# A change to a kernel

A Trainium2 kernel in Tile. Each change is traced through the code before it is run; then its result is given, and at the end why.

## The inputs

From the reference program:

~~~python
D_MODEL = 1024
BATCH = 1
SEQ = 256
DEPTH = 2
CHUNK = 64
N_META = 16
CONV_WIDTH = 31
POOL_WINDOWS = (2, 4, 8, 16)
N_POOL_GROUPS = len(POOL_WINDOWS)
POOL_GROUP = D_MODEL // N_POOL_GROUPS
D_FF = 2816
N_EXPERTS = 8
TOP_K = 2
D_FF_EXPERT = 3584
N_MIX_A = (DEPTH + 1) // 2
N_MIX_B = DEPTH // 2
N_DENSE = (DEPTH + 1) // 2
N_MOE = DEPTH // 2
RMS_EPS = 1e-6
LN_EPS = 1e-5
DEPTH_2 = 1
HEAD_DIM = 64
NSA_HEADS = 8
NSA_KV_GROUPS = 2
NSA_HPG = NSA_HEADS // NSA_KV_GROUPS
NSA_WIDTH = NSA_HEADS * HEAD_DIM
NSA_KV_WIDTH = NSA_KV_GROUPS * HEAD_DIM
CMP_LEN = 32
CMP_STRIDE = 16
CMP_HIDDEN = 2 * HEAD_DIM
SLC_BLOCK = 64
SLC_TOPN = 16
WINDOW = 512
MOBA_HEADS = 8
MOBA_WIDTH = MOBA_HEADS * HEAD_DIM
MOBA_BLOCK = 256
MOBA_TOPK = 3
TOTAL_HEADS = NSA_HEADS + MOBA_HEADS
Q_CHUNK = 32
COL_WIDTHS = (NSA_WIDTH, 6 * NSA_KV_WIDTH, 3 * NSA_HEADS, NSA_WIDTH, 3 * MOBA_WIDTH, MOBA_WIDTH, 2 * D_MODEL)
DEPTH_3 = 1
LRU_W = 256
LRU_BLOCKS = 4
LRU_BLOCK_W = LRU_W // LRU_BLOCKS
def setup_inputs(seed=0):
    out = dict(first_inputs(seed))
    for name, value in second_inputs(seed + 1).items():
        if name != "x":
            out[name + "_2"] = value
    for name, value in third_inputs(seed + 2).items():
        if name != "x":
            out[name + "_3"] = value
    return out
def setup_inputs(seed=0):
    import zlib
    import numpy as np
    out = dict(_drawn_inputs(seed))
    spreads = {}
    factors = {'cmp_pe_k_2': 8.0,
     'norm_mix_g_3': 5.151,
     'lru_ba_3': 26.22,
     'lru_bx_3': 8.0,
     'mlstm_ig_b_3': 64.0,
     'norm_ffn_g_3': 5.549,
     'final_norm_g_3': 7.673}
    for name, (base, spread) in spreads.items():
        noise = np.random.default_rng([zlib.crc32(name.encode()), seed]).standard_normal(out[name].shape)
        drawn = base * np.exp(spread * noise) if base else spread * noise
        out[name] = __import__('jax').numpy.asarray(drawn.astype(out[name].dtype))
    for name, factor in factors.items():
        out[name] = (out[name] * factor).astype(out[name].dtype)
    return out
~~~

## The kernel

This version passes the check below. Parts that the changes do not touch are left out, as marked.

~~~python
from contextlib import ExitStack
import concourse.bass as bass
import concourse.tile as tile
from concourse import mybir
F32 = mybir.dt.float32
F32R = mybir.dt.float32r
I32 = mybir.dt.int32
AF = mybir.ActivationFunctionType
OP = mybir.AluOpType
AX = mybir.AxisListType
PSUM = bass.MemoryType.PSUM
P = 128
D = 1024
KC = D // P
SEQ = 256
NMETA = 16
T0 = SEQ + NMETA
TAPS = 31
FF = 2816
NE = 8
FE = 3584
HD = 64
BIG = 1e30
def f(x):
    return x.bitcast(F32)
class Kit:
    def __init__(self, ctx, tc):
# ... lines 28 to 34 stand in the diff
        nc = self.nc
        jp = self.const.tile([P, P], F32, name="jp")
        nc.gpsimd.iota(jp, pattern=[[1, P]], base=0, channel_multiplier=-1,
                       allow_small_or_imprecise_dtypes=True)
        self.ident = self.const.tile([P, P], F32, name="ident")
        nc.vector.tensor_scalar(self.ident, jp, 0.0, None, op0=OP.is_equal)
        self.identr = self.const.tile([P, P], F32R, name="identr")
        nc.vector.tensor_copy(self.identr, self.ident)
        self.upper = self.const.tile([P, P], F32, name="upper")
        nc.vector.tensor_scalar(self.upper, jp, 0.0, None, op0=OP.is_gt)
        self.jp = jp
        self.slots = self.const.tile([P, 2 * P], F32, name="slots")
        nc.gpsimd.iota(self.slots, pattern=[[1, 2 * P]], base=0, channel_multiplier=0,
                       allow_small_or_imprecise_dtypes=True)
        self.mean_w = self.const.tile([P, P], F32, name="mean_w")
        nc.vector.memset(self.mean_w, 1.0 / D)
        self.ones = self.const.tile([P, P], F32, name="ones")
        nc.vector.memset(self.ones, 1.0)
        self.eps = self.const.tile([P, 2], F32, name="eps")
        nc.vector.memset(self.eps[:, 0:1], 1e-6)
        nc.vector.memset(self.eps[:, 1:2], 1e-5)
    def mm_tile(self, shape, name="mm"):
        self.turn = 1 - self.turn if self.wide else 0
        return self.ps.tile(shape, F32, tag=("mm", "sc")[self.turn], name=name, bufs=2)
    def sc_tile(self, shape, name="sc"):
        return self.ps.tile(shape, F32, tag="sc", name=name, bufs=2)
    def acc_tile(self, shape, name="acc"):
        return self.ps.tile(shape, F32, tag="acc", name=name, bufs=2)
    def tp_tile(self, shape, dt=F32, name="tp"):
        return self.ps.tile(shape, dt, tag="tp", name=name, bufs=2)
    def stream(self, parts, key=None, turn=False):
        raw = self.pre.pop(key, None) if key is not None else None
        return self.parts_of(self.load(parts) if raw is None else raw, turn)
    def load(self, parts):
        nc = self.nc
        if not isinstance(parts, (list, tuple)):
            parts = [parts]
        if parts[0].shape[1] == KC:
# ... lines 73 to 79 stand in the diff
                nc.sync.dma_start(raw[:, :, at:at + v.shape[2]], v)
                at += v.shape[2]
            else:
                nc.sync.dma_start(raw[:, at:at + v.shape[1], :], v)
                at += v.shape[1]
        return raw
    def parts_of(self, raw, turn=False):
        nc = self.nc
        _, a, n = raw.shape
        hi = self.hip.tile([P, a, n], F32R, tag="whi", name="whi")
        lo = self.lop.tile([P, a, n], F32R, tag="wlo", name="wlo")
        if turn:
            for y in range(2):
                r, h, l = (t[:, :, y * P:(y + 1) * P].rearrange("p a (x d) -> p a x d", x=2) if t is raw else
                           t.rearrange("p a (x y d) -> p a x y d", x=2, y=2)[:, :, :, y, :]
                           for t in (raw, hi, lo))
                nc.scalar.copy(h, r)
                nc.vector.tensor_sub(l, r, f(h))
            return hi, lo
        step = -(-a // self.pieces)
        for k in range(0, a, step):
            ks = slice(k, min(k + step, a))
            nc.scalar.copy(hi[:, ks, :], raw[:, ks, :])
            nc.vector.tensor_sub(lo[:, ks, :], raw[:, ks, :], f(hi[:, ks, :]))
        return hi, lo
    def mm3(self, out, lhi, llo, rhi, rlo, start, stop):
        mm = self.nc.tensor.matmul
        mm(out, lhi, rhi, start=start, stop=False)
        mm(out, lhi, rlo, start=False, stop=False)
        mm(out, llo, rhi, start=False, stop=stop)
    def split(self, hi, lo, src):
        self.nc.scalar.copy(hi, src)
# ... lines 112 to 117 left out
    def load_vectors(self, name, queue, groups):
# ... lines 119 to 121 left out
        at = 0
        with self.tc.tile_pool(name=name + "r", bufs=1, reuse_waits="tile") as pool:
# ... lines 124 to 126 left out
            for names, ap in groups:
                for k, n in enumerate(names):
# ... lines 129 to 150 left out
    def warm(self, func, after, square=False):
# ... lines 152 to 187 left out
        ps = self.tp_tile([P, 2, P])
        self.nc.tensor.matmul(ps, self.ones, d, start=True, stop=True)
# ... lines 190 to 199 left out
        whi, wlo = w
# ... lines 201 to 209 left out
        ps = [self.mm_tile([P, n], name=f"pr{i}") for i in range(2)]
        done = 0
        for whi, wlo in ws:
# ... lines 213 to 228 left out
        ps = [[(self.mm_tile if i else self.acc_tile)([P, 512], name=f"po{i}{h}") for h in range(2)]
              for i in range(2)]
# ... lines 231 to 244 left out
def first_dense(K, I, xT, r1):
    tc, nc = K.tc, K.nc
    with ExitStack() as s0:
        main = s0.enter_context(tc.tile_pool(name="l0", bufs=1, reuse_waits="tile"))
# ... lines 249 to 251 left out
        with ExitStack() as s1:
            inp = s1.enter_context(tc.tile_pool(name="inp", bufs=1, reuse_waits="tile"))
# ... lines 254 to 275 left out
        with tc.tile_pool(name="conv", bufs=1, reuse_waits="tile") as cv:
            conformer(K, I, cv, uhi, ulo, r)
        r = main.tile([P, T0], F32, name="r2")
        with tc.tile_pool(name="ffn0", bufs=1, reuse_waits="tile") as fp:
# ... lines 280 to 320 left out
def conformer(K, I, cv, uhi, ulo, r):
# ... lines 322 to 359 left out
    for t in range(4):
# ... lines 361 to 363 left out
        def ev_g(j, ps):
            sg = cv.tile([P, T0], F32, name="sg", bufs=2)
            nc.vector.tensor_mul(sg, ps, r)
            nc.scalar.activation(sg, sg, AF.Sigmoid, bias=K.v("b_g", 2 * t + j))
            sig[j] = sg
# ... lines 369 to 393 left out
    ps = K.mm_tile([P, T0])
# ... lines 395 to 398 left out
    for i in range(c):
        nc.vector.tensor_sub(y[:, i, :], y[:, i, :], m0)
        K.add_square(cv, ss, y[:, i, :], i, tag="sg")
# ... lines 402 to 406 left out
    K.add_square(cv, ss, y[:, c, :], c, tag="sg")
# ... lines 408 to 420 left out
def gate_up_cols(K, pool, wg_of, wu_of, uhi, ulo, r, hhi, hlo, n):
    nc = K.nc
    for t in range(FF // 256):
        wg = K.stream(wg_of(t))
        wu = K.stream(wu_of(t))
        sg = {}
        def ev_g(j, ps):
# ... lines 428 to 433 left out
            sg[j] = s
        def ev_u(j, ps):
            h = pool.tile([P, n], F32, name="hid", bufs=2)
            nc.vector.tensor_mul(h, ps, sg[j])
# ... lines 438 to 442 left out
def first_pool(K, I, xT, r):
    tc, nc = K.tc, K.nc
    with ExitStack() as s0:
        pp = s0.enter_context(tc.tile_pool(name="pool", bufs=1, reuse_waits="tile"))
        whi, wlo = K.stream(I["pool_w_group"][0].rearrange("g (k p) n -> p (g k) n", p=P))
        hi = pp.tile([P, KC, SEQ], F32R, name="plhi")
        lo = pp.tile([P, KC, SEQ], F32R, name="pllo")
        xg, cur = {}, {}
# ... lines 451 to 455 left out
        for g in (3, 2, 1, 0):
            eng = nc.gpsimd if g >= 2 else nc.vector
            for j in range(2):
                (nc.gpsimd if g == 3 else nc.vector).tensor_mul(xg[g][:, j, :], xg[g][:, j, :], r)
            w, cur[g], step = 2 << g, xg[g], 1
            while step < w:
                nxt = pp.tile([P, 2, T0], F32, name=f"pw{g}", bufs=2)
                eng.tensor_add(nxt[:, :, 2 * step - 1:], cur[g][:, :, 2 * step - 1:],
                               cur[g][:, :, step - 1:T0 - step])
                cur[g], step = nxt, 2 * step
        for g in (1, 0, 2, 3):
            cs = slice(2 * g, 2 * g + 2)
            d = pp.tile([P, 2, SEQ], F32, name="pd", bufs=2)
            nc.vector.scalar_tensor_tensor(d, cur[g][:, :, NMETA:], 0.5 / (1 << g), xg[g][:, :, NMETA:],
                                           op0=OP.mult, op1=OP.subtract)
            K.split(hi[:, cs, :], lo[:, cs, :], d)
            for j in range(2):
                c = 2 * g + j
                ps = K.mm_tile([P, SEQ])
                s = slice(j * P, (j + 1) * P)
                for k in range(2):
                    K.mm3(ps, whi[:, 2 * g + k, s], wlo[:, 2 * g + k, s], hi[:, 2 * g + k, :],
                          lo[:, 2 * g + k, :], k == 0, k == 1)
                nc.vector.scalar_tensor_tensor(xT[:, c, NMETA:], ps, K.v("pool_scale", c), xT[:, c, NMETA:],
                                               op0=OP.mult, op1=OP.add)
class Moe:
    def __init__(self, K, I, pool, h3T, row, wr, g, i8, slots):
        self.K, self.I, self.pool, self.row = K, I, pool, row
        tc, nc = K.tc, K.nc
        self.comb = pool.tile([P, 2, NE], F32, name="comb")
        self.slot = pool.tile([P, 2, NE], F32, name="slot")
        self.rms = pool.tile([P, 2], F32, name="rms")
# ... lines 488 to 494 stand in the diff
            for i in range(2):
                for c in range(KC):
                    nc.tensor.matmul(pl[:, i, :], h3T[:, c, i * P:(i + 1) * P], wr[:, c, :],
                                     start=c == 0, stop=c == KC - 1)
            L, m, oh = self.choose(tmp, pl, i8)
            sq = tmp.tile([P, 2, 2], F32, name="sq")
            for i in range(2):
                for h in range(2):
                    ns = slice(h * 512, (h + 1) * 512)
                    tp = K.tp_tile([P, 512])
                    for q in range(4):
                        nc.tensor.transpose(tp[:, q * P:(q + 1) * P],
                                            h3T[:, 4 * h + q, i * P:(i + 1) * P], K.ident)
                    nc.scalar.copy(row[:, i, ns], tp)
                    xr = tmp.tile([P, 512], F32, name="xr", bufs=2)
                    nc.gpsimd.tensor_mul(xr, row[:, i, ns], g[:, ns])
                    K.split(self.xhi[:, i, ns], self.xlo[:, i, ns], xr)
            for i in range(2):
                for h in range(2):
                    junk = tmp.tile([P, 512], F32, name="xr", bufs=2)
                    nc.scalar.activation(junk, row[:, i, h * 512:(h + 1) * 512], AF.Square,
                                         accum_out=sq[:, i, h:h + 1])
            nc.vector.tensor_add(self.rms, sq[:, :, 0], sq[:, :, 1])
            nc.scalar.activation(self.rms, self.rms, AF.Sqrt, bias=K.eps[:, 0:1], scale=1.0 / D)
            nc.vector.reciprocal(self.rms, self.rms)
            self.m, self.oh = m, oh
    def choose(self, tmp, pl, i8):
        K = self.K
        nc = K.nc
        L = tmp.tile([P, 2, NE], F32, name="L")
        nc.vector.tensor_copy(L, pl)
        m = self.pool.tile([P, 2, 2], F32, name="m")
        ix = tmp.tile([P, 2, 2], F32, name="ix")
        oh = [self.pool.tile([P, 2, NE], F32, name=f"oh{k}") for k in range(2)]
        L2 = tmp.tile([P, 2, NE], F32, name="L2")
        t = tmp.tile([P, 2, NE], F32, name="t")
        cur = L
        for k in range(2):
            nc.vector.tensor_reduce(m[:, k, :], cur, axis=AX.X, op=OP.max)
            mb = m[:, k, :][:, :, None].to_broadcast([P, 2, NE])
            nc.vector.tensor_tensor(t, cur, mb, op=OP.is_lt)
            nc.vector.scalar_tensor_tensor(t, t, float(2 * NE), i8, op0=OP.mult, op1=OP.add)
            nc.vector.tensor_reduce(ix[:, k, :], t, axis=AX.X, op=OP.min)
            nc.vector.tensor_tensor(oh[k], i8, ix[:, k, :][:, :, None].to_broadcast([P, 2, NE]),
                                    op=OP.is_equal)
            if k == 0:
                nc.vector.scalar_tensor_tensor(L2, oh[0], -3e38, L, op0=OP.mult, op1=OP.add)
                cur = L2
        M = tmp.tile([P, 2, NE], F32, name="M")
        nc.vector.tensor_add(M, oh[0], oh[1])
        pp = K.mm_tile([P, 2, NE])
        nc.tensor.matmul(pp[:, 0, :], K.upper, M[:, 0, :], start=True, stop=True)
        nc.tensor.matmul(pp[:, 1, :], K.ones, M[:, 0, :], start=True, stop=False)
        nc.tensor.matmul(pp[:, 1, :], K.upper, M[:, 1, :], start=False, stop=True)
        nc.vector.tensor_scalar(t, M, 1.0, -4.0 * SEQ, op0=OP.subtract, op1=OP.mult)
        nc.vector.tensor_add(self.slot, pp[:, 0:2, :], t)
        mx = tmp.tile([P, 1], F32, name="mx")
        pc = K.mm_tile([P, NE])
        for i in range(2):
            nc.tensor.matmul(pc, K.ones, M[:, i, :], start=i == 0, stop=i == 1)
        nc.vector.tensor_reduce(mx, pc, axis=AX.X, op=OP.max)
        nc.vector.tensor_copy(self.over, mx[0:1, :])
        return L, m, oh
    def combine(self):
        nc, tmp, m, oh = self.K.nc, self.pool, self.m, self.oh
        e = tmp.tile([P, 2, 3], F32, name="e")
        t = tmp.tile([P, 2, NE], F32, name="tc")
        nc.vector.tensor_sub(e[:, :, 0], m[:, 1, :], m[:, 0, :])
        nc.vector.tensor_mul(e[:, :, 0], e[:, :, 0], self.rms)
        nc.scalar.activation(e[:, :, 0], e[:, :, 0], AF.Exp)
        nc.vector.tensor_scalar(e[:, :, 2], e[:, :, 0], 1.0, None, op0=OP.add)
        nc.vector.reciprocal(e[:, :, 1], e[:, :, 2])
        nc.vector.tensor_mul(e[:, :, 2], e[:, :, 0], e[:, :, 1])
        nc.vector.tensor_mul(self.comb, oh[0], e[:, :, 1][:, :, None].to_broadcast([P, 2, NE]))
        nc.vector.tensor_mul(t, oh[1], e[:, :, 2][:, :, None].to_broadcast([P, 2, NE]))
        nc.vector.tensor_add(self.comb, self.comb, t)
    def pair(self, pool, e0, base):
        K = self.K
# ... lines 573 to 580 stand in the diff
                                        self.slot[:, i, e0 + j:e0 + j + 1], None, op0=OP.is_equal)
        for c0 in range(0, KC, 2):
            for src, dst, eng in ((self.xhi, gh, nc.scalar.copy), (self.xlo, gl, nc.vector.tensor_copy)):
                ps = K.tp_tile([P, 2, 2 * P])
                for c in range(2):
                    cs = slice((c0 + c) * P, (c0 + c + 1) * P)
                    for i in range(2):
                        nc.tensor.matmul(ps[:, c, :], src[:, i, cs], sel[:, i, :], start=i == 0, stop=i == 1)
                eng(dst[:, c0:c0 + 2, :], ps)
        rp = K.tp_tile([P, 2])
        rs = pool.tile([P, 2], F32, name="rs", bufs=2)
        for j in range(2):
            for i in range(2):
                nc.tensor.matmul(rp[:, j:j + 1], f(sel[:, i, j * P:(j + 1) * P]), self.rms[:, i:i + 1],
                                 start=i == 0, stop=i == 1)
        nc.vector.tensor_copy(rs, rp)
        tp = K.tp_tile([P, 2, SEQ], F32R)
        for j in range(2):
            for i in range(2):
                nc.tensor.transpose(tp[:, j, i * P:(i + 1) * P], sel[:, i, j * P:(j + 1) * P], K.identr)
        nc.vector.tensor_copy(selT, f(tp))
        return gh, gl, selT, rs
    def expert(self, pool, e, j, gathered):
        K, I = self.K, self.I
        nc = K.nc
        gh, gl, selT, rs = gathered
        r = rs[:, j:j + 1]
        js = slice(j * P, (j + 1) * P)
        WG, WU, WD = (view(I[n][0, e]) for n in ("moe_w_gate", "moe_w_up", "moe_w_down"))
        NB = FE // 512
        py = [K.acc_tile([P, 512], name=f"py{h}") for h in range(2)]
        down = None
# ... lines 613 to 623 left out
        for b in range(NB):
            bs = slice(b * 512, (b + 1) * 512)
            pgu = []
            for W in (WG, WU):
                ps = K.mm_tile([P, 512])
                for k0 in (0, 4):
                    whi, wlo = K.stream(W[:, k0:k0 + 4, bs])
                    for k in range(4):
                        K.mm3(ps, gh[:, k0 + k, js], gl[:, k0 + k, js], whi[:, k, :], wlo[:, k, :],
                              k0 + k == 0, k0 + k == KC - 1)
                pgu.append(ps)
            sg = pool.tile([P, 512], F32, name="msg", bufs=2)
            nc.scalar.activation(sg, pgu[0], AF.Silu, scale=r)
            nc.vector.scalar_tensor_tensor(sg, pgu[1], r, sg, op0=OP.mult, op1=OP.mult)
            K.pieces = 1
            if down is not None:
                run_down(down)
            tp = K.tp_tile([P, 512])
            for q in range(4):
                nc.tensor.transpose(tp[:, q * P:(q + 1) * P], sg[:, q * P:(q + 1) * P], K.ident)
            hh = pool.tile([P, 512], F32R, name="mhh", bufs=2)
            hl = pool.tile([P, 512], F32R, name="mhl", bufs=2)
            K.split(hh, hl, tp)
            down = (b, hh, hl)
        run_down(down)
        for h in range(2):
            ns = slice(h * 512, (h + 1) * 512)
            yh = pool.tile([P, 512], F32R, name="yh", bufs=1)
            yl = pool.tile([P, 512], F32R, name="yl", bufs=1)
            K.split(yh, yl, py[h])
            for i in range(2):
                ts = slice(i * P, (i + 1) * P)
                ps = K.tp_tile([P, 512])
                nc.tensor.matmul(ps, selT[:, j, ts], yh, start=True, stop=False)
                nc.tensor.matmul(ps, selT[:, j, ts], yl, start=False, stop=True)
# ... lines 659 to 673 stand in the diff
    wr = pool.tile([P, KC, NE], F32, name="wr")
    nc.scalar.dma_start(wr, view(I["moe_w_router"][0]))
    for c in range(KC):
        nc.vector.tensor_scalar(wr[:, c, :], wr[:, c, :], K.v("ffn1", c), None, op0=OP.mult)
    i8 = pool.tile([P, 2, NE], F32, name="i8")
    nc.gpsimd.iota(i8, pattern=[[0, 2], [1, NE]], base=0, channel_multiplier=0,
                   allow_small_or_imprecise_dtypes=True)
    return wr, K.row_bcast(pool, I["ffn_norm_g"][1], "gffn"), i8
def first_moe(K, I, h3T, row, router, routed, ahead, cap=P):
    tc, nc = K.tc, K.nc
    with ExitStack() as s0:
        pool = s0.enter_context(tc.tile_pool(name="moe", bufs=1, reuse_waits="tile"))
        moe = Moe(K, I, pool, h3T, row, *router, K.slots)
        routed()
        with tc.tile_pool(name="moe_a", bufs=1, reuse_waits="tile") as work:
            moe.run(work, 0)
        ahead()
# ... lines 691 to 697 stand in the diff
def second_loads(I):
    W = view(I["w_in_2"][0])
    return [[W[:, :, 0:128], W[:, :, 256:384]], [W[:, :, 128:256], W[:, :, 384:512]],
            W[:, :, 512:768], [W[:, :, 768:896], W[:, :, 1024:1152]]]
def second_block(K, I, x, rows):
    tc, nc = K.tc, K.nc
    W = view(I["w_in_2"][0])
    sl = slopes()
    with ExitStack() as s0:
        b2 = s0.enter_context(tc.tile_pool(name="b2", bufs=1, reuse_waits="tile"))
        uhi = b2.tile([P, KC, SEQ], F32R, tag="big0", name="uhi")
        ulo = b2.tile([P, KC, SEQ], F32R, tag="big1", name="ulo")
        first = second_loads(I)
        w = K.stream(first[0], "b20", turn=True)
        K.gain_turn(uhi, ulo, x, "fpre2")
        st = {n: b2.tile([P, 2], F32, name=f"st_{n}") for n in ("r1", "r2", "s", "t")}
        g = K.rows["gfin_row"]
        for i in range(2):
            junk = b2.tile([P, D], F32, tag="y0", name="junk")
            nc.scalar.activation(junk, x[:, i, :], AF.Square, accum_out=st["r1"][:, i:i + 1])
        for i in range(2):
            nc.vector.tensor_mul(x[:, i, :], x[:, i, :], g)
            junk = b2.tile([P, D], F32, tag="y0", name="junk")
            nc.scalar.activation(junk, x[:, i, :], AF.Square, accum_out=st["r2"][:, i:i + 1])
        nc.scalar.activation(st["r1"], st["r1"], AF.Sqrt, bias=K.eps[:, 0:1], scale=1.0 / D)
        nc.vector.reciprocal(st["r1"], st["r1"])
        nc.vector.tensor_mul(st["t"], st["r1"], st["r1"])
        nc.vector.tensor_mul(st["r2"], st["r2"], st["t"])
        nc.scalar.activation(st["r2"], st["r2"], AF.Sqrt, bias=K.eps[:, 0:1], scale=1.0 / D)
        K.warm(AF.Exp, st["r2"])
        nc.vector.reciprocal(st["r2"], st["r2"])
        s = st["s"]
# ... lines 730 to 741 left out
                w = K.stream(first[1], "b21", turn=True)
            K.proj_cols(w, uhi, ulo, SEQ, lambda j, ps: nc.vector.tensor_mul(qa[:, 2 * t + j, :], ps, sb8))
        kv = b2.tile([P, 2, SEQ], F32, tag="kb", name="kv")
        K.proj_cols(K.stream(first[2], "b22", turn=True), uhi, ulo, SEQ,
                    lambda j, ps: nc.vector.tensor_mul(kv[:, j, :], ps, sb))
        kT = b2.tile([P, 2, SEQ], F32, name="kT")
        K.proj_cols(K.stream(first[3], "b23"), uhi, ulo, SEQ,
                    lambda j, ps: nc.vector.tensor_mul(kT[:, j, :], ps, sb))
        dm = b2.tile([P, 3 * P], F32, name="dm")
        nc.gpsimd.iota(dm[:, P:], pattern=[[-1, SEQ]], base=P, channel_multiplier=1,
                       allow_small_or_imprecise_dtypes=True)
        nc.gpsimd.affine_select(out=dm[:, P:], in_=dm[:, P:], pattern=[[-1, SEQ]], base=P,
                                channel_multiplier=1, compare_op=OP.is_ge, fill=BIG)
        nc.gpsimd.tensor_copy(dm[:, 0:P], dm[:, 2 * P:])
        vr = b2.tile([P, 2, 2, 2, 3 * HD], F32, tag="vr", name="vr")
        nc.gpsimd.memset(vr, 0.0)
        K.proj_rows([K.stream([W[:, :, 896:1024], W[:, :, 1152:1280]])], uhi, ulo,
                    lambda i, ps: nc.scalar.activation(
                        vr[:, i, :, :, HD:2 * HD], ps.rearrange("p (b g d) -> p b g d", b=2, g=2), AF.Copy,
                        scale=s[:, i:i + 1]))
        K.wide = False
        gates = b2.tile([P, 2, 24], F32, name="gates")
        def ev_gate(j, ps):
            gt = b2.tile([24, SEQ], F32, name="gt")
            nc.vector.tensor_mul(gt, ps[0:24], sb[0:24])
            nc.scalar.activation(gt, gt, AF.Tanh, scale=0.5)
            tp = K.tp_tile([P, 2, 24])
            for i in range(2):
                nc.tensor.transpose(tp[:, i, :], gt[:, i * P:(i + 1) * P], K.ident[0:24, 0:24])
            nc.vector.tensor_scalar(gates, tp, 1.0, 0.5, op0=OP.add, op1=OP.mult)
        K.proj_cols(K.stream(W[:, :, 1280:1304]), uhi, ulo, SEQ, ev_gate, width=24)
        kc = b2.tile([P, 2, 15], F32, name="kc")
        vblk = b2.tile([P, 8, HD], F32, name="vblk")
# ... lines 775 to 781 stand in the diff
                for c in range(4 * b + 2 * t, 4 * b + 2 * t + 2):
                    th = b2.tile([P, SEQ], F32, tag="m", name="th", bufs=2)
                    nc.scalar.activation(th, z[:, c, :], AF.Tanh, scale=0.5)
                    nc.vector.scalar_tensor_tensor(z[:, c, :], th, 1.0, z[:, c, :], op0=OP.add, op1=OP.mult)
        ya = b2.tile([P, 2, 4, SEQ], F32R, tag="y0", name="ya")
        ys = [[ya[:, 0], ya[:, 1]]]
        def out_gated(b, c, po):
            y = b2.tile([P, SEQ], F32, tag="m", name="y", bufs=2)
            nc.vector.scalar_tensor_tensor(y, po, 0.5, z[:, 4 * b + c, :], op0=OP.mult, op1=OP.mult)
            K.split(ys[b][0][:, c, :], ys[b][1][:, c, :], y)
        def nsa(c):
            po = K.acc_tile([P, SEQ], name=f"pa{c}")
            gs = slice(c // 2 * HD, c // 2 * HD + HD)
            for b in range(2):
                attend(K, b2, dm, po, [sl[4 * c], sl[4 * c + 2]],
                       lambda j: (qa[gs, 2 * c % 4 + j, :], kT[gs, b, :]),
                       lambda j, i: vr[:, i, b, c // 2, HD - j * HD:3 * HD - j * HD],
                       gates[:, :, 8 + 8 * b + 2 * c:10 + 8 * b + 2 * c], b == 0, False)
            nc.tensor.matmul(po, vblk[:, 2 * c:2 * c + 2, :], ptc, start=False, stop=True)
            return po
        po = nsa(0)
        gated(1304, 0)
        out_gated(0, 0, po)
        for c in range(1, 4):
            out_gated(0, c, nsa(c))
        qb = b2.tile([P, 4, SEQ], F32, name="qb")
        kb = b2.tile([P, 4, SEQ], F32, tag="kb", name="kb")
        for t in range(2):
            cols(1816 + 256 * t, lambda j: qb[:, 2 * t + j, :], sb8)
            cols(2328 + 256 * t, lambda j: kb[:, 2 * t + j, :], sb)
        vb = b2.tile([P, 2, 4, 3 * HD], F32, name="vb")
        nc.gpsimd.memset(vb, 0.0)
        def ev_vb(i, ps):
            pv = ps.rearrange("p (c j d) -> p c j d", c=4, j=2)
            for j in range(2):
                nc.scalar.activation(vb[:, i, :, 2 * j * HD:(2 * j + 1) * HD], pv[:, :, j, :], AF.Copy,
                                     scale=s[:, i:i + 1])
        rows_of(K, W, 2840, uhi, ulo, ev_vb)
        gated(3352, 1)
        ys.append([b2.tile([P, 4, SEQ], F32R, tag=t, name=f"yb{t}") for t in ("qa", "vr")])
        for c in range(4):
            po = K.acc_tile([P, SEQ], name=f"pb{c}")
            attend(K, b2, dm, po, [sl[4 * c + 1], sl[4 * c + 3]],
# ... lines 825 to 831 stand in the diff
                for c in range(2 * t, 2 * t + 2):
                    nc.scalar.activation(sg[b][:, c, :], sg[b][:, c, :], AF.Tanh, scale=0.5)
        mhi = b2.tile([P, KC, SEQ], F32R, tag="big0", name="mhi")
        mlo = b2.tile([P, KC, SEQ], F32R, tag="big1", name="mlo")
        for b, n in enumerate(("w_branch_a_2", "w_branch_b_2")):
            for t in range(2):
                whi, wlo = K.stream(view(I[n][0])[:, :, t * 512:(t + 1) * 512])
                for j in range(4):
                    c = 4 * t + j
                    cs = slice(j * P, (j + 1) * P)
                    ps = K.mm_tile([P, SEQ])
                    for k in range(4):
                        K.mm3(ps, whi[:, k, cs], wlo[:, k, cs], ys[b][0][:, k, :], ys[b][1][:, k, :],
                              k == 0, k == 3)
                    nc.vector.scalar_tensor_tensor(sg[b][:, c, :], sg[b][:, c, :], 1.0, ps,
                                                   op0=OP.add, op1=OP.mult)
                    if b:
                        nc.vector.tensor_add(sg[1][:, c, :], sg[0][:, c, :], sg[1][:, c, :])
                        K.split(mhi[:, c, :], mlo[:, c, :], sg[1][:, c, :])
        K.wide = True
        g = K.row_bcast(rows, I["norm_post_2"][0], "g")
        K.warm(AF.Sqrt, sg[1][:, 0, :], square=True)
        rs = b2.tile([P, 2, 3], F32, name="rso")
        r = b2.tile([P, 2, D], F32, tag="y0", name="r")
        def ev_out(i, ps):
            for h in range(2):
                junk = b2.tile([P, 512], F32, tag="s", name="junk", bufs=2)
                nc.scalar.activation(junk, ps[h], AF.Square, scale=0.5, accum_out=rs[:, i, h:h + 1])
            nc.vector.tensor_add(rs[:, i, 2:3], rs[:, i, 0:1], rs[:, i, 1:2])
            nc.scalar.activation(rs[:, i, 2:3], rs[:, i, 2:3], AF.Sqrt, bias=K.eps[:, 0:1], scale=1.0 / D)
            nc.vector.reciprocal(rs[:, i, 2:3], rs[:, i, 2:3])
            nc.vector.tensor_scalar(rs[:, i, 2:3], rs[:, i, 2:3], 0.5, None, op0=OP.mult)
            for h in range(2):
                ns = slice(h * 512, (h + 1) * 512)
                nc.vector.scalar_tensor_tensor(r[:, i, ns], ps[h], rs[:, i, 2:3], g[:, ns], op0=OP.mult, op1=OP.mult)
                nc.vector.tensor_add(x[:, i, ns], x[:, i, ns], r[:, i, ns])
        K.out_rows(view(I["w_o_2"][0]), mhi, mlo, KC, ev_out)
def rows_of(K, W, c0, uhi, ulo, evac, n=512):
    step = 2048 // n
# ... lines 871 to 877 stand in the diff
        src = I[f"cmp_w1_{n}_2"][0].rearrange("l d e -> d l e")
        for h in range(2):
            nc.scalar.dma_start(w1[h][b * HD:(b + 1) * HD], src[:, 16 * h:16 * h + 16, :])
        nc.scalar.dma_start(pe[:, b * HD:(b + 1) * HD], I[f"cmp_pe_{n}_2"][0])
        nc.scalar.dma_start(w2[:, 2 * b, :], I[f"cmp_w2_{n}_2"][0])
    nc.vector.tensor_copy(w2[:, 1, :], w2[:, 0, :])
    peT = b2.tile([P, 32], F32, name="peT")
    tp = K.tp_tile([P, 32])
    nc.tensor.transpose(tp, pe, K.ident[0:32, 0:32])
    nc.vector.tensor_copy(peT, tp)
    blk = b2.tile([P, 32, 2, 2, 16], F32, tag="y0", name="blk")
    nc.gpsimd.memset(blk, 0.0)
    for b in range(2):
        bs = slice(b * HD, (b + 1) * HD)
        for g in range(2):
            kg = kv[bs, g, :]
            src = bass.AP(tensor=kg.tensor, offset=kg.offset, ap=[list(kg.ap[0]), [1, 32], [16, 15]])
            nc.vector.tensor_tensor(blk[bs, :, b, g, 0:15], src,
                                    peT[bs, :, None].to_broadcast([HD, 32, 15]), op=OP.add)
    ph = K.mm_tile([HD, P])
    for l in range(32):
        nc.tensor.matmul(ph, blk[:, l].rearrange("p b g n -> p (b g n)"), w1[l // 16][:, l % 16, :],
                         start=l == 0, stop=l == 31)
    hc = b2.tile([HD, P], F32, name="hc")
    nc.vector.tensor_copy(hc, ph)
    th = b2.tile([HD, P], F32, name="hct")
    nc.scalar.activation(th, hc, AF.Tanh, scale=0.5)
    nc.vector.tensor_scalar(th, th, 1.0, 0.5, op0=OP.add, op1=OP.mult)
    nc.vector.tensor_mul(hc, hc, th)
    tp = K.tp_tile([P, 2, 2, 16])
    nc.tensor.transpose(tp, hc, K.ident[0:HD, 0:HD])
    hk = b2.tile([P, 2, 2, 16], F32, name="hk")
# ... lines 910 to 921 left out
    nc.gpsimd.iota(own, pattern=[[16, 2], [32, 4], [1, 16]], base=0, channel_multiplier=-1,
# ... lines 923 to 928 left out
def cmp_attention(K, b2, qa, kc, gates, pt, sl):
    nc = K.nc
    dist = b2.tile([P, 2, 15], F32, name="dist")
    nc.gpsimd.iota(dist, pattern=[[P, 2], [-16, 15]], base=-31, channel_multiplier=1,
# ... lines 933 to 964 left out
    tp = K.tp_tile([P, 2, P])
# ... lines 966 to 975 left out
        ps = K.sc_tile([P, 3 * P])
# ... lines 977 to 979 left out
    tiles = (slice(0, P), slice(P, 3 * P))
# ... lines 981 to 992 left out
        tp = K.tp_tile([P, 3 * P])
# ... lines 994 to 999 left out
def third_mix(K, I, x):
    tc, nc = K.tc, K.nc
    W = view(I["w_in_3"][0])
    with ExitStack() as s0:
        b3 = s0.enter_context(tc.tile_pool(name="b3", bufs=1, reuse_waits="tile"))
        uhi = b3.tile([P, KC, SEQ], F32R, tag="big0", name="uhi")
        ulo = b3.tile([P, KC, SEQ], F32R, tag="big1", name="ulo")
        with tc.tile_pool(name="b3n", bufs=1, reuse_waits="tile") as tmp:
# ... lines 1008 to 1011 left out
        wk = s0.enter_context(tc.tile_pool(name="b3w", bufs=1, reuse_waits="tile"))
# ... lines 1013 to 1016 left out
        for d in (slice(0, P), slice(2 * P, 3 * P)):
            nc.gpsimd.affine_select(out=causal[:, d], in_=causal[:, d], pattern=[[1, P]], base=0,
                                    channel_multiplier=-1, compare_op=OP.is_ge, fill=-BIG)
            nc.gpsimd.affine_select(out=strict[:, d], in_=strict[:, d], pattern=[[1, P]], base=0,
# ... lines 1021 to 1034 left out
        for b, n in enumerate(("mlstm_ig_b_3", "mlstm_fg_b_3")):
# ... lines 1036 to 1060 left out
        sg = {}
        for n, c0, tag in ((16, 0, "sg"), (4, 16, "q1"), (4, 20, "q0")):
            t = wk.tile([P, n, SEQ], F32, tag=tag, name=f"sg{c0}")
            for i in range(n):
                sg[c0 + i] = t[:, i, :]
        for t in range(12):
            cols(2312 + 256 * t, 256,
                 lambda j, ps: nc.scalar.activation(sg[2 * t + j], ps, AF.Sigmoid))
# ... lines 1069 to 1071 left out
        mp = s0.enter_context(tc.tile_pool(name="b3m", bufs=1, reuse_waits="tile"))
        for t in range(4):
            whi, wlo = K.stream([v[:, :, t * 256:(t + 1) * 256] for v in WB])
            for j in range(2):
# ... lines 1076 to 1078 left out
                for b in range(3):
# ... lines 1080 to 1083 left out
                    nc.vector.tensor_mul(m[min(b, 1)], ps, sg[8 * b + c])
# ... lines 1085 to 1112 left out
def stick_breaking(K, wk, strict, sqk, sv, y):
    nc = K.nc
    with K.tc.tile_pool(name="stick", bufs=1, reuse_waits="tile") as tmp:
# ... lines 1116 to 1151 left out
def mlstm(K, wk, causal, qk, gio, mv, mo, y):
    nc = K.nc
    with K.tc.tile_pool(name="mlstm", bufs=1, reuse_waits="tile") as tmp:
# ... lines 1155 to 1167 left out
        tp = K.tp_tile([P, 2, 2, 4])
        for b, n in enumerate(("a", "en")):
# ... lines 1170 to 1207 left out
def rg_lru(K, I, wk, lx, lg, y):
    nc = K.nc
    with K.tc.tile_pool(name="lru", bufs=1, reuse_waits="tile") as tmp:
        gw = tmp.tile([P, 2, 2, P], F32, name="gw")
        nc.vector.memset(gw, 0.0)
        for b, n in enumerate(("lru_wa_3", "lru_wx_3")):
# ... lines 1214 to 1225 left out
        for c in range(2):
            t = {n: tmp.tile([P, SEQ], F32, name=f"lr_{n}", bufs=1) for n in "riav"}
            for b, n in enumerate("ri"):
# ... lines 1229 to 1242 left out
def third_ffn(K, I, x, out):
    tc, nc = K.tc, K.nc
    with ExitStack() as s0:
        fp = s0.enter_context(tc.tile_pool(name="ffn3", bufs=1, reuse_waits="tile"))
        uhi = fp.tile([P, KC, SEQ], F32R, name="uhi")
        ulo = fp.tile([P, KC, SEQ], F32R, name="ulo")
        with tc.tile_pool(name="ffn3n", bufs=1, reuse_waits="tile") as tmp:
            K.row_norm_turn(tmp, uhi, ulo, x, "ffn3")
        hp = s0.enter_context(tc.tile_pool(name="ffn3h", bufs=1, reuse_waits="tile"))
        NF = FF // P
        hhi = hp.tile([P, NF, SEQ], F32R, name="hhi")
        hlo = hp.tile([P, NF, SEQ], F32R, name="hlo")
        W = view(I["w_ffn_in_3"][0])
        gate_up_cols(K, hp, lambda t: W[:, :, t * 256:(t + 1) * 256],
                     lambda t: W[:, :, FF + t * 256:FF + (t + 1) * 256], uhi, ulo, None,
                     [hhi[:, k, :] for k in range(NF)], [hlo[:, k, :] for k in range(NF)], SEQ)
        K.out_rows(view(I["w_ffn_out_3"][0]), hhi, hlo, NF, lambda i, ps: add_halves(nc, x, i, ps))
    with tc.tile_pool(name="last", bufs=1, reuse_waits="tile") as tmp:
        g = K.row_bcast(tmp, I["final_norm_g_3"], "glast")
        r = K.row_rstd(tmp, x)
        for i in range(2):
            nc.vector.scalar_tensor_tensor(x[:, i, :], x[:, i, :], r[:, i:i + 1], g,
                                           op0=OP.mult, op1=OP.mult)
            nc.sync.dma_start(out[0, i * P:(i + 1) * P, :], x[:, i, :])
def body(tc, I, out):
    nc = tc.nc
    with ExitStack() as ctx:
        K = Kit(ctx, tc)
        cols = ctx.enter_context(ExitStack())
        cp = cols.enter_context(tc.tile_pool(name="cols", bufs=1, side="right"))
        xT = cp.tile([P, KC, T0], F32, name="xT")
        r1 = cp.tile([P, T0], F32, name="r1")
        first_dense(K, I, xT, r1)
        cp = cols.enter_context(tc.tile_pool(name="cols2", bufs=1, side="right", reuse_waits="tile"))
        router = router_weights(K, I, cp)
        K.load_vectors("vec2", nc.scalar, (
            (("gfin",), I["final_norm_g"].rearrange("(o n) -> o n", o=1)), (("pre2",), I["norm_pre_2"]),
            (("mix3",), I["norm_mix_g_3"]), (("ffn3",), I["norm_ffn_g_3"]),
            (("lru_ba",), I["lru_ba_3"]), (("lru_bx",), I["lru_bx_3"]), (("lru_lam",), I["lru_lambda_3"]),
            (("lru_conv",), I["conv_lru_w_3"][0]), (("m_conv",), I["conv_mlstm_w_3"][0])))
        K.gain_product("fpre2", "gfin", "pre2")
        first_pool(K, I, xT, r1)
        rows = ctx.enter_context(tc.tile_pool(name="rows", bufs=1, reuse_waits="tile"))
# ... lines 1286 to 1292 stand in the diff
        third_mix(K, I, row)
        third_ffn(K, I, row, out)
_INS = (
    "x", "meta_tokens", "conv_w_pw1", "conv_b_pw1", "conv_w_dw", "conv_b_dw", "conv_ln_g", "conv_ln_b",
    "conv_w_pw2", "conv_b_pw2", "pool_w_group", "pool_scale", "ffn_w_gate", "ffn_w_up", "ffn_w_down",
    "moe_w_router", "moe_w_gate", "moe_w_up", "moe_w_down", "mix_norm_g", "ffn_norm_g", "final_norm_g",
    "norm_pre_2", "w_in_2", "cmp_pe_k_2", "cmp_w1_k_2", "cmp_w2_k_2", "cmp_pe_v_2", "cmp_w1_v_2",
    "cmp_w2_v_2", "w_branch_a_2", "w_branch_b_2", "w_o_2", "norm_post_2", "norm_mix_g_3", "w_in_3",
    "conv_lru_w_3", "lru_wa_3", "lru_ba_3", "lru_wx_3", "lru_bx_3", "lru_lambda_3", "conv_mlstm_w_3",
    "mlstm_ig_b_3", "mlstm_fg_b_3", "w_out_lru_3", "w_out_mlstm_3", "w_out_sb_3", "w_o_3",
    "norm_ffn_g_3", "w_ffn_in_3", "w_ffn_out_3", "final_norm_g_3",
)
def kernel(**inputs):
    import numpy as np
    import concourse.bacc as bacc
    from concourse.bass_utils import run_bass_kernel_spmd
    nc = bacc.Bacc("TRN2", target_bir_lowering=False, num_devices=1)
    arrays, I = {}, {}
    for name in _INS:
        a = np.ascontiguousarray(inputs[name])
        arrays[f"in_{name}_dram"] = a
        I[name] = nc.dram_tensor(f"in_{name}_dram", a.shape, mybir.dt.from_np(a.dtype),
                                 kind="ExternalInput").ap()
    out = nc.dram_tensor("out_0_dram", (1, SEQ, D), F32, kind="ExternalOutput").ap()
    with tile.TileContext(nc) as tc:
        body(tc, I, out)
    r = run_bass_kernel_spmd(nc, [arrays], core_ids=[0])
    return r.results[0]["out_0_dram"]
~~~

## The check

Each version is built for the chip and then run in the instruction-level simulator with its race detector on. The run must end, and the outputs must be finite and agree with the reference within bounds. A version can fail by a data race, a semaphore race, a deadlock, NaN or inf, wrong values, a read of memory that it has not written, or a refusal by the build. The simulator fills memory that was never written with NaN and refuses most reads of bytes that still belong to an earlier tile. Tile gives a tile its slot at its first write; tiles of one tag take their slots in the order in which the code first writes them, while other ready work may be reordered; a deadlock over slots is found when the kernel is built.

## Change 1, to the kernel above

~~~diff
--- before.py
+++ after.py
@@ -28,7 +28,8 @@
         self.tc, self.nc = tc, tc.nc
         self.rows, self.pre, self.pieces, self.wide, self.turn = {}, {}, 2, True, 0
         self.const = ctx.enter_context(tc.tile_pool(name="const", bufs=1, reuse_waits="tile"))
-        self.rawp = ctx.enter_context(tc.tile_pool(name="rawp", bufs=8))
+        self.raws = 8
+        self.rawp = ctx.enter_context(tc.tile_pool(name="rawp", bufs=1))
         self.hip = ctx.enter_context(tc.tile_pool(name="hip", bufs=3))
         self.lop = ctx.enter_context(tc.tile_pool(name="lop", bufs=2))
         self.ps = ctx.enter_context(tc.tile_pool(name="ps", bufs=1, space=PSUM))
@@ -73,7 +74,7 @@
             a, n = KC, sum(v.shape[2] for v in parts)
         else:
             a, n = sum(v.shape[1] for v in parts), parts[0].shape[2]
-        raw = self.rawp.tile([P, a, n], F32, tag="raw", name="raw")
+        raw = self.rawp.tile([P, a, n], F32, tag="raw", name="raw", bufs=self.raws)
         at = 0
         for v in parts:
             if parts[0].shape[1] == KC:
@@ -488,7 +489,7 @@
         self.over = pool.tile([1, 1], I32, name="over")
         self.xhi = pool.tile([P, 2, D], F32R, name="xhi")
         self.xlo = pool.tile([P, 2, D], F32R, name="xlo")
-        self.iota = slots
+        self.iota, self.depth = slots, 2
         with ExitStack() as s:
             tmp = s.enter_context(tc.tile_pool(name="route", bufs=1, reuse_waits="tile"))
             pl = K.mm_tile([P, 2, NE])
@@ -573,8 +574,8 @@
         nc = K.nc
         sel = pool.tile([P, 2, 2 * P], F32R, name="sel", bufs=1)
         selT = pool.tile([P, 2, SEQ], F32R, name="selT", bufs=2)
-        gh = pool.tile([P, KC, 2 * P], F32R, name="gh", bufs=2)
-        gl = pool.tile([P, KC, 2 * P], F32R, name="gl", bufs=2)
+        gh = pool.tile([P, KC, 2 * P], F32R, name="gh", bufs=self.depth)
+        gl = pool.tile([P, KC, 2 * P], F32R, name="gl", bufs=self.depth)
         for i in range(2):
             for j in range(2):
                 nc.vector.tensor_scalar(sel[:, i, j * P:(j + 1) * P], self.iota[:, base:base + P],
@@ -659,15 +660,16 @@
                 nc.vector.scalar_tensor_tensor(self.row[:, i, ns], ps, self.comb[:, i, e:e + 1],
                                                self.row[:, i, ns], op0=OP.mult, op1=OP.add)
     def run(self, pool, base):
-        nxt = self.pair(pool, 0, base)
+        ahead = {}
         if base == 0:
+            ahead[0] = self.pair(pool, 0, base)
             self.combine()
         for e in range(NE):
             j = e % 2
             if j == 0:
-                cur = nxt
-            elif e + 1 < NE:
-                nxt = self.pair(pool, e + 1, base)
+                cur = ahead.pop(e) if e in ahead else self.pair(pool, e, base)
+            elif self.depth == 2 and e + 1 < NE:
+                ahead[e + 1] = self.pair(pool, e + 1, base)
             self.expert(pool, e, j, cur)
 def router_weights(K, I, pool):
     nc = K.nc
@@ -691,7 +693,9 @@
         most = nc.values_load(moe.over[0:1, 0:1], min_val=0, max_val=SEQ)
         with tc.If(most > cap):
             with tc.tile_pool(name="moe_b", bufs=1, reuse_waits="tile") as work:
+                K.rawp, rawp, K.raws, raws, moe.depth = work, K.rawp, 2, K.raws, 1
                 moe.run(work, P)
+                K.rawp, K.raws = rawp, raws
     K.pieces = 2
 def slopes():
     return [float(2.0 ** (-8.0 * i / 16)) for i in range(1, 17)]
@@ -775,7 +779,7 @@
         compress(K, I, b2, kv, kc, vblk)
         ptc = b2.tile([P, 2, P], F32, name="ptc")
         cmp_attention(K, b2, qa, kc, gates, ptc, sl)
-        z = K.rawp.tile([P, 8, SEQ], F32, tag="raw", name="z")
+        z = K.rawp.tile([P, 8, SEQ], F32, tag="raw", name="z", bufs=K.raws)
         def gated(c0, b):
             for t in range(2):
                 cols(c0 + 256 * t, lambda j: z[:, 4 * b + 2 * t + j, :], sb)
@@ -825,7 +829,7 @@
                    lambda j: (qb[j * HD:(j + 1) * HD, c, :], kb[j * HD:(j + 1) * HD, c, :]),
                    lambda j, i: vb[:, i, c, j * HD:(j + 2) * HD], None, True, True)
             out_gated(1, c, po)
-        sg = [K.rawp.tile([P, 8, SEQ], F32, tag="raw", name=f"sg{b}") for b in range(2)]
+        sg = [K.rawp.tile([P, 8, SEQ], F32, tag="raw", name=f"sg{b}", bufs=K.raws) for b in range(2)]
         for b in range(2):
             for t in range(4):
                 cols(3864 + 1024 * b + 256 * t, lambda j: sg[b][:, 2 * t + j, :], sb)
@@ -871,7 +875,7 @@
     K.proj_rows([K.stream(W[:, k:k + step, c0:c0 + n]) for k in range(0, KC, step)], uhi, ulo, evac)
 def compress(K, I, b2, kv, kc, vblk):
     nc = K.nc
-    w1 = [K.rawp.tile([P, 16, P], F32, tag="raw", name=f"w1{h}") for h in range(2)]
+    w1 = [K.rawp.tile([P, 16, P], F32, tag="raw", name=f"w1{h}", bufs=K.raws) for h in range(2)]
     pe = b2.tile([32, P], F32, name="pe")
     w2 = b2.tile([P, 3, HD], F32, name="w2")
     for b, n in enumerate("kv"):
@@ -1286,7 +1290,7 @@
         row = rows.tile([P, 2, D], F32, name="row")
         def ahead():
             K.rows["gfin_row"] = K.row_bcast(rows, I["final_norm_g"], "g")
-            for k, parts in enumerate(second_loads(I)[:0]):
+            for k, parts in enumerate(second_loads(I)):
                 K.pre[f"b2{k}"] = K.load(parts)
         first_moe(K, I, xT[:, :, NMETA:], row, router, cols.close, ahead)
         second_block(K, I, row, rows)
~~~

### Trace

1. Inventory, in diff order.
   - Kit init: `rawp` goes from a pool default of 8 to a default of 1, and `self.raws = 8` is added.
   - `load`: the tag "raw" tile passes `bufs=self.raws`.
   - Moe init: `self.depth = 2` joins `self.iota`.
   - `pair`: `gh` and `gl` take `bufs=self.depth`.
   - `run`: the variable `nxt` becomes a dict `ahead`; the early gather happens only at depth 2, and pair 0 is early only at base 0.
   - `first_moe`: inside the If, `K.rawp` is `work`, `K.raws` is 2 and `moe.depth` is 1; `rawp` and `raws` are restored afterwards.
   - `z`, `sg0`, `sg1` and `w1` (two tiles) pass `bufs=K.raws`.
   - `ahead()`: the slice `[:0]` is removed, so four raw tiles are loaded before the If and kept in `K.pre`.

2. Slot count of "raw" in the outer pool. Question: does any printed user fall back to the default of 1? The printed users are `load`, `z`, both `sg` and both `w1`, and each passes the count. Outside the If `K.raws` is 8, so the tag keeps 8 slots. A per-tile `bufs` on a pool with default 1 is already how `mm_tile` asks for 2. Slot size: `[P,8,256]` F32 is 8192 bytes, `[P,4,512]` is 8192 and `[P,16,128]` is 8192, so 65536 bytes in all, as before. Left-out lines could hold another `rawp` user; none is visible.

3. The tuple assignment. `K.rawp, rawp, K.raws, raws, moe.depth = work, K.rawp, 2, K.raws, 1` evaluates its right side first: (work, outer pool, 2, 8, 1). The local `rawp` is therefore the outer pool and `raws` is 8. `K.rawp, K.raws = rawp, raws` puts both back while `work` is still open. The trace of the If body always executes in Python, whatever `most` is at run time, so the restore always happens. `moe.depth` stays 1, but `moe` is not used afterwards.

4. `run(work, 0)` at depth 2. `ahead[0]` is pair 0, then `combine`. e=0 pops 0 and runs the expert. e=1 stores `ahead[2]` before expert 1. e=2 pops 2. e=7 tests `8 < 8`, false. The order of pair, combine and expert matches the old code exactly.

5. `run(work, P)` at depth 1. `ahead` is empty. e=0 calls `pair(pool, 0, P)`; e=1 makes nothing and uses `cur`; e=2 calls `pair(pool, 2, P)`; e=6 is the last. `pair` uses `slot[:, i, e0 + j]`, so e0 = 0, 2, 4, 6 selects experts e0 and e0+1, as `j = e % 2` expects. `comb` was filled by `combine` in the first run and lives in the `moe` pool; `rms` and `slot` do too.

6. Could `gh` with one slot block for ever? The first write for pair 2 needs the release of pair 0's `gh`, whose last reader is the gate/up matmuls of expert 1. Those come earlier in the code and need nothing from pair 2. The PE gather matmuls of pair 2 write `tp` tiles (two slots), evacuated by ACT into `gh` and by DVE into `gl`; they stand behind expert 1's matmuls. No reverse edge exists. `selT` keeps two slots and `sel` one, as before.

7. Could raw with two slots in `work` block? Each `K.stream(W[:, k0:k0 + 4, bs])` calls `load` and then `parts_of` at once, so a raw tile's only readers are the ACT copy and the DVE subtraction right behind it. The third load waits for the first tile's subtraction, which needs a `wlo` slot, freed by earlier matmuls. The chain runs backwards in program order only. The body of `run_down` is left out (613-623); whether it holds several raws is not shown.

8. Space in `moe_b`. Removed: one `gh` and one `gl`, each 8×256×4 = 8192 bytes, 16384 in all. Added: two raw slots of 8192, 16384 in all. The difference is 0 bytes, provided the hidden down load is also at most 8192 per tile. `moe_a` is unchanged with its two `gh` and two `gl`, so the peak does not move.

9. The prefetch. `second_loads` gives four entries. Entry 0 has two parts of shape [P,8,128], so `n` = 256; the DMAs fill columns 0:128 and 128:256. Entry 2 is one view of width 256. Entry 3 is again two parts. All four tiles are wholly written, 8192 bytes each. Keys are b20 to b23, and `second_block` pops "b20", "b21", "b22" and "b23" with `first[0]` to `first[3]`, the same parts the fallback would load. No second pop finds stale data, since `pop` removes the entry.

10. Held slots across the If. Before it, the four loads take slots freed by `moe_a` experts. Within it, every `load` goes to `work`, so no instruction in the block asks for an outer raw slot; four held of eight cannot starve it. After it, b20 takes no new slot, and four are free in any case. `z`, `w1` and `sg` come after the four are consumed.

11. Do the loads' bytes survive? The outer `rawp` region is below `rows`, `moe` and `moe_b` in pool order and is never closed, so the If's DMA writes into `work` cannot fall on them. The new DMA writes in `moe_b` land where `moe_a` tiles were; `reuse_waits="tile"` with tracked accesses orders them after the PE and DVE reads there. The later b2 tiles over `moe_b` raws wait likewise.

12. Is the wait for a prefetch DMA sound when it is placed after a conditional block that issues more DMAs? The Trainium skill's page "DMA: Bandwidth & Descriptors" warns that two DMAs in flight on one semaphore can fill each other's count. All waits here are generated, with none handwritten, and the `row_bcast` row loaded in `ahead` is already filled before the If and read after it. The printed lines show no unordered pair, though how counts are joined after the branch is not visible.

13. `K.pieces`: experts set 1, and `K.pieces = 2` follows the If. `load` does not read it, so the prefetch is unaffected; `parts_of` for b20 uses the turned branch.

14. Weighing. No certain fault appears. The riskiest new access is the read of the b20 to b23 raws after the If, closed by `K.rawp, ... = work, ...`, which keeps the block off the held slots, and by `K.pre` handing over the very tiles loaded. Residual risk lies in the hidden `run_down` and the join of waits. The forecast is a pass.

Verdict before the run: it passes the check (chance of passing: 79 in 100).

### Result

The version passed the check.

## Why change 1 passed

A near version deadlocked:

~~~text
DeadlockException: Deadlock detected!
Tile sel_14351 (needed by I-14355, InstTensorScalarPtr from kernel.py::581) is waiting for a slot of tag 'sel' (without tag= or offset=, a tile's tag is its name) of pool 'moe_b' (bufs=1); all of that tag's slots are held by sel_12522.
Tile gh_12524 (needed by I-12535, InstTensorCopy from kernel.py::590) is waiting for a slot of tag 'gh' (without tag= or offset=, a tile's tag is its name) of pool 'moe_b' (bufs=1); all of that tag's slots are held by gh_11575.
[cut]
~~~

From that version to this one:

~~~diff
--- before.py
+++ after.py
@@ -661,13 +661,14 @@
                                                self.row[:, i, ns], op0=OP.mult, op1=OP.add)
     def run(self, pool, base):
-        nxt = self.pair(pool, 0, base)
+        ahead = {}
         if base == 0:
+            ahead[0] = self.pair(pool, 0, base)
             self.combine()
         for e in range(NE):
             j = e % 2
             if j == 0:
-                cur = nxt
-            elif e + 1 < NE:
-                nxt = self.pair(pool, e + 1, base)
+                cur = ahead.pop(e) if e in ahead else self.pair(pool, e, base)
+            elif self.depth == 2 and e + 1 < NE:
+                ahead[e + 1] = self.pair(pool, e + 1, base)
             self.expert(pool, e, j, cur)
 def router_weights(K, I, pool):
~~~

In the If block `gh` and `gl` have one slot each, because `moe.depth` is 1. Pair 2's first write to `gh` therefore needs pair 0's `gh` released, and its last readers are expert 1's gate/up matmuls. In `run`, `elif self.depth == 2 and e + 1 < NE` makes no early gather at depth 1, and `ahead.pop(e) if e in ahead else self.pair(pool, e, base)` gathers pair 2 only at e=2, after `expert` 1 is written.

The near version traced `nxt = self.pair(pool, e + 1, base)` before `self.expert(pool, e, j, cur)`. Its message fits: `gh_12524` in `moe_b` (bufs=1) waits for `gh_11575`, likely pair 2 behind pair 0. Expert 1's transposes likely stand behind pair 2's gather matmuls in the order in which the code first writes the `tp` tiles. Those need `tp` slots, of which there are two, emptied only by copies into the blocked `gh` and `gl`. `sel_14351` waiting for `sel_12522` is likely pair 4 behind pair 2, a consequence.

In `moe_a` the same early gather is safe because depth 2 gives a second slot. The deciding rule is that a tile needs a released slot at its first write; it comes from the stated checker rules and the message.

The trace in hindsight. The forecast was right. Step 6 decided it: expert 1's readers "come earlier in the code and need nothing from pair 2", which is exactly the order the near version lacked. Steps 4 and 5 traced the guard that gives this order. Steps 7 and 8 rested partly on the left-out body of `run_down`, and steps 2 and 12 left other `rawp` users and the joining of waits after the branch open. The pass settles, for the checker, that two raw slots in `moe_b` do not deadlock and that the space fits, since both are found at the build. It settles that the prefetched tiles survive the If only for the branch that the inputs took; the printed text does not show whether `most > cap` held. It does not settle chip behaviour, which was not run.

To carry over. When a change cuts a gathered tile's slots from two to one, check that no call writing the next tile of that tag is traced before the last reader of the current one where that reader depends on the new tile's work, as through the shared `tp` slots here; to run one step ahead, a prefetch needs the second slot.
